# A change to a kernel

A Trainium2 kernel in raw Bass. Each change is traced through the code before it is run; then its result is given, and at the end why.

## The inputs

From the reference program:

~~~python
D_MODEL = 1024
BATCH = 1
SEQ = 512
DEPTH = 1
D_MIX = D_MODEL
DA_HEADS = 4
DA_HEAD_DIM = 64
DA_VAL_DIM = 2 * DA_HEAD_DIM
DA_QK = DA_HEADS * 2 * DA_HEAD_DIM
DA_WIDTH = DA_HEADS * DA_VAL_DIM
ML_HEADS = 4
ML_HEAD_DIM = (D_MIX - DA_WIDTH) // ML_HEADS
ML_WIDTH = ML_HEADS * ML_HEAD_DIM
ML_CONV = 4
ML_CHUNK = 64
IN_SPLITS = (DA_QK, DA_QK, DA_WIDTH, ML_WIDTH, ML_WIDTH, ML_WIDTH, ML_WIDTH, ML_HEADS, ML_HEADS)
N_IN = sum(IN_SPLITS)
MEM_LEN = 256
X_HEADS = 4
X_HEAD_DIM = D_MODEL // X_HEADS
N_GROUPS = 4
EXPERTS_PER_GROUP = 8
N_EXPERTS = N_GROUPS * EXPERTS_PER_GROUP
TOP_K = 2
D_EXPERT = 512
MOE_BLOCK = 128
Q_BLOCK = 128
ROPE_THETA = 10000.0
EPS = 1e-6
DEPTH_2 = 2
N_A = DEPTH_2 // 2
N_B = DEPTH_2 - N_A
CONV_CH = D_MODEL
CONV_W = 3
HEAD_DIM = 64
N_HEADS = D_MODEL // HEAD_DIM
N_KV_HEADS = 4
GROUP = N_HEADS // N_KV_HEADS
WINDOW = 128
BLOCK = 128
ROT_DIM = HEAD_DIM // 4
ROPE_THETA_2 = 500000.0
NEG_INF = -1e30
_drawn_inputs = setup_inputs
def setup_inputs(seed=0):
    out = dict(first_inputs(seed))
    for name, value in second_inputs(seed + 1).items():
        if name != "x":
            out[name + "_2"] = value
    return out
def setup_inputs(seed=0):
    import zlib
    import numpy as np
    out = dict(_drawn_inputs(seed))
    spreads = {}
    factors = {'ml_conv_b': 2.809,
     'ml_norm_g': 2.915,
     'norm_x_g': 4.585,
     'norm_mem_g': 5.724,
     'b_router_group': 3.744,
     'b_router_expert': 4.88,
     'ln_a_2': 2.677,
     'ln_kv_2': 8.0,
     'k_norm_2': 8.0,
     'ln_b_2': 8.0,
     'q_norm_2': 8.0,
     'sinks_2': 64.0}
    for name, (base, spread) in spreads.items():
        noise = np.random.default_rng([zlib.crc32(name.encode()), seed]).standard_normal(out[name].shape)
        drawn = base * np.exp(spread * noise) if base else spread * noise
        out[name] = jnp.asarray(drawn.astype(out[name].dtype))
    for name, factor in factors.items():
        out[name] = (out[name] * factor).astype(out[name].dtype)
    return out
~~~

## The kernel

This version passes the check below. Parts that the changes do not touch are left out, as marked.

~~~python
import math
from contextlib import ExitStack
import numpy as np
import concourse.bass as bass
from concourse import mybir
F32 = mybir.dt.float32
F32R = mybir.dt.float32r
BF16 = mybir.dt.bfloat16
I32 = mybir.dt.int32
U32 = mybir.dt.uint32
ALU = mybir.AluOpType
ACT = mybir.ActivationFunctionType
AX = mybir.AxisListType
P = 128
D = 1024
SEQ = 512
NT = SEQ // P
KD = D // P
MEM = 256
MT = MEM // P
HEADS = 4
# ... lines 22 to 38 left out
ROT = 16
CHUNK = 4096
HALF = CHUNK // 2
GATE_M = 36
CONST_COLS = [("ident", P), ("mask_qk", P), ("mask_kq", P), ("rot", P), ("before", P), ("ones", P),
              ("slot_row", P), ("item_row", ITEMS), ("tok_col", NT), ("band", 2 * P),
              ("cos2", NT * ROT // 2), ("sin2", NT * ROT // 2), ("half_col", 1)]
CONST_AT = {}
# ... lines 47 to 51 left out
def shape_constants():
    c = np.zeros((P, CONST_N), np.float32)
    def put(name, a):
        at, n = CONST_AT[name]
        c[:, at:at + n] = np.asarray(a, np.float32).reshape(P, n)
    i = np.arange(P)
    put("ident", np.eye(P))
# ... lines 59 to 76 left out
    rows = lambda a: a.reshape(NT, P, ROT // 2).transpose(1, 0, 2).reshape(P, -1)
    put("cos2", rows(np.cos(ang)))
    put("sin2", rows(np.sin(ang)))
# ... lines 80 to 87 left out
def first_plan():
# ... lines 89 to 140 left out
    closed = [what for what, _ in plan]
    opened = list(closed)
    early = [("wo", 0, t) for t in range(NT)]
    for what in early:
        opened.remove(what)
    at = opened.index(("y_t", 4))
    opened[at:at] = early
    late = [("wo", 1, t) for t in range(NT)]
    for what in late:
        opened.remove(what)
    at = opened.index(("mem_t", 0))
    opened[at:at] = [("skip", t) for t in range(NT)] + late
    return opened, closed, dict(plan)
def cross_out(i):
# ... lines 155 to 161 stand in the diff
            if half or name != "c":
# ... lines 163 to 169 stand in the diff
                opened.append(what)
                by[what] = engine
            if closes:
                closed.append(what)
    turned = lambda t: [("x5_t", t, b) for b in range(2)]
    uses("dve", [("wa", 0, t) for t in range(NT)], closes=False)
    for t in range(NT):
        uses("dve", [("wa", 1, t)], closes=False)
        closed += [("wa", 0, t), ("wa", 1, t)]
        if t >= 1:
            uses("dve", turned(t - 1))
    uses("act", [("kv", t) for t in range(NT - 1)], closes=False)
    uses("dve", turned(NT - 1))
    uses("act", [("kv", NT - 1)], closes=False)
    closed += [("kv", t) for t in range(NT)]
# ... lines 185 to 201 left out
    return opened, closed, by
# ... lines 203 to 206 left out
class Use:
    def __init__(self, n, what, by, filled, after, of_engine):
        self.what, self.bank, self.by, self.opened = what, n % 8, by, n
        self.filled = filled
        self.after = after
        self.emptied = of_engine
def number(opened, closed, by, base, act0, dve0):
    assert sorted(str(what) for what in opened if what[0] != "skip") == sorted(map(str, closed))
    count, emptied = {"act": act0, "dve": dve0}, {}
    for what in closed:
        count[by[what]] += 1
        emptied[what] = count[by[what]]
    filled = {what: base + n + 1 for n, what in enumerate(closed)}
    uses = {}
    for n, what in enumerate(opened):
        if what[0] == "skip":
            continue
        last = opened[n - 8] if n >= 8 else None
        if last and last[0] == "skip":
            last = opened[n - 16]
        after = (by[last], emptied[last]) if last else None
# ... lines 228 to 235 left out
def build(nc, a, out):
# ... lines 237 to 239 left out
    V, _, _ = number(*second_plan(), n1, act1, dve1)
    ctx = ExitStack()
    with ctx:
        def sb(name, cols, dt=F32, parts=P):
            return ctx.enter_context(nc.sbuf_tensor(name, [parts, cols], dt))
        sems = {}
        def sem(name):
            if name not in sems:
                sems[name] = ctx.enter_context(nc.semaphore(name))
            return sems[name]
# ... lines 250 to 256 left out
        X = sb("X", NT * D)
        XN = region("XN", NT * D)
        HT = region("HT", KD * SEQ)
# ... lines 260 to 264 left out
        E = region("E", NT * SEQ)
# ... lines 266 to 271 left out
        bank = [ctx.enter_context(nc.psum_tensor(f"bank{i}", [P, 512], F32)) for i in range(8)]
        xn_dram = nc.dram_tensor("xn_dram", (2 * SEQ, 512), F32).ap()
        y_dram = nc.dram_tensor("y_dram", (4 * SEQ, 512), F32).ap()
        def const(name, rows=P):
            at, n = CONST_AT[name]
            return cst[0:rows, at:at + n]
        ident = const("ident")
        taken = [0]
        def col(n):
            at = taken[0]
            taken[0] += n
            assert taken[0] <= 1504
            return small[:, at:at + n]
# ... lines 285 to 292 left out
        ss, ms, root, rstd = col(80), col(80), col(80), col(80)
# ... lines 294 to 298 left out
        def f3(t, shape, at=0):
            n = int(np.prod(shape))
            v = t[:, at:at + n]
# ... lines 302 to 304 left out
        x_rows, xn, hT = f3(X, (NT, D)), f3(XN, (NT, D)), f3(HT, (KD, SEQ))
        w_gates = E[:, 1024:1024 + 8 * KD].rearrange("p (k n) -> p k n", k=KD)
        w_gates_split = [f3(E, (KD, GATE_M), 1152 + KD * GATE_M * s) for s in range(2)]
        cosT, sinT = E[:, 0:SEQ], E[:, SEQ:2 * SEQ]
# ... lines 309 to 314 left out
        e_buf = f3(E, (2, 2, SEQ))
# ... lines 316 to 326 left out
        mem_rows = f3(A1, (MT, D))
# ... lines 328 to 330 left out
        xqT, xkT, xv_rows = f3(A0, (KD, SEQ)), f3(B2, (KD, MEM)), f3(B0, (MT, D))
        xe = f3(E, (4, MEM))
        xn2, spare2 = f3(A0, (NT, D)), f3(B1, (2, D))
# ... lines 334 to 336 left out
        xg = [E[:, 0:512], E[:, 512:1024], B0[:, 1536:2048]]
        y_sb = [E[:, 1024:1536], E[:, 1536:2048]]
# ... lines 339 to 354 left out
        bank_filled = sem("bank_filled")
# ... lines 356 to 358 left out
        def then_own(eng, ins, step, n):
            n[0] += 1
            ins.then_inc(step, 1)
# ... lines 362 to 372 left out
        of_group = f3(E, (NT, GROUPS, PER_GROUP), 1280)
        of_choice, of_choice8 = f3(E, (2, NT, EXPERTS), 1280), f3(E, (2 * NT, EXPERTS), 1280)
# ... lines 375 to 379 left out
        cnt, nov, ovend, ovbase, zero32 = (E[:, 1024 + EXPERTS * n:1024 + EXPERTS * (n + 1)] for n in range(5))
        cnt_steps = f3(E, (EXPERTS, TILES - 1), 1536)
        rk_steps = f3(E, (2 * NT, TILES - 1), 1760)
        over_cmp = E[0:1, 1280:1280 + (OVER + 1) * EXPERTS]
        over_row = E[0:1, 1900:1900 + OVER + 1]
        y_back = [f3(XN if t < 2 else A0, (2, D), 2048 * (t % 2)) for t in range(NT)]
        g_fin, g_a_row = B0[:, 0:D], B0[:, D:2 * D]
        x3g = [y_back[t][:, 1, :] for t in range(NT)]
        cbuf, zbuf = f3(B2, (4, SEQ)), f3(B0, (4, SEQ))
        vbuf = f3(B1, (4, SEQ + CONV2 - 1))
        cacc = f3(E, (4, SEQ))
        xn5, spare5 = f3(E, (2, D)), f3(B2, (2, D))
        k_rows, v_rows2 = f3(B0, (NT * WKV, WD)), f3(B0, (NT, WKV * WD), NT * WKV * WD)
        q_rows = f3(XN, (NT, D))
        sq_buf = f3(E, (4, SEQ))
# ... lines 395 to 397 left out
        wpT = f3(E, (2, 2, 4 * P))
# ... lines 399 to 404 left out
        def add_chunk(name, src, us, last, by_half=True):
# ... lines 406 to 410 left out
        for n, name in enumerate(("mq", "mk", "mv", "mo")):
# ... lines 412 to 423 left out
        for n in range(2):
            for f, name in ((1, "c"), (2, "u"), (3, "z"), (0, "b")):
                add_chunk(f"{name}{n}", w_cols(w_a, D * f + 512 * n), V, (name, 4 * n + 3), name != "c" or n > 0)
# ... lines 427 to 431 left out
        for n in range(2):
            add_chunk(f"zz{n}", w_cols(w_b, D + 512 * n), V, ("zz", 4 * n + 3), n == 0)
# ... lines 434 to 440 left out
        def quarter(g, high):
            at = HALF * (g % 2)
            return f3(ring[(2 if high else 0) + g // 2 % 2], (4, 512), at)
# ... lines 444 to 474 left out
        def _(sp):
            consts_loaded = sem("consts_loaded")
            for t in range(NT):
                sp.dma_start(x_rows[:, t, :], a["x"][0, P * t:P * t + P, :]).then_inc(sem(f"x_loaded{t}"), 16)
# ... lines 479 to 545 left out
            for t in range(NT):
                for c in range(2):
                    src = y_dram.rearrange("(h r) n -> r h n", h=2)[512 * c + P * t:512 * c + P * t + P]
                    sp.dma_start(y_back[t][:, c, :].rearrange("p (h n) -> p h n", h=2), src)\
                      .then_inc(sem(f"y_back{t}"), 16)
                if t == 1:
                    sp.dma_start(g_fin, a["norm_final_g"].partition_broadcast(P)).then_inc(sem("g_fin_loaded"), 16)
# ... lines 553 to 557 left out
            for t in range(NT):
                for n in range(2):
                    wait_emptied(sp, V["wb", n, t])
                    sp.dma_start(out[0, P * t:P * t + P, 512 * n:512 * n + 512],
                                 x_rows[:, t, 512 * n:512 * n + 512]).then_inc(sem("out_stored"), 16)
            sp.wait_ge(sem("out_stored"), 16 * 2 * NT)
        @block.gpsimd
        def _(pool):
            more = sem("more_loaded2")
# ... lines 567 to 587 left out
            for dst, src in loads[:early]:
                pool.dma_start(dst, src, allow_slow_non_contiguous=True).then_inc(more, 16)
# ... lines 590 to 593 left out
            for dst, src in loads[early:]:
                pool.dma_start(dst, src, allow_slow_non_contiguous=True).then_inc(more, 16)
# ... lines 596 to 610 left out
            for t in range(NT):
                pool.dma_start(x_rows[:, t, :], a["x"][0, P * t:P * t + P, :]).then_inc(sem("x_again"), 16)
# ... lines 613 to 634 left out
            def gather_rows(q, s="xg_loaded", at=None):
                at = idx_g[q] if at is None else at
# ... lines 637 to 678 left out
            pool.nop().then_inc(sem("rows_stored"), 1)
# ... lines 680 to 688 left out
        def _(pe):
            done = [0]
            def fill(us, *what):
                u = us[what]
                assert u.opened == done[0], what
                done[0] += 1
                if u.after:
                    pe.wait_ge(emptied[u.after[0]], u.after[1])
                return bank[u.bank]
            def spin(o, n):
                for _ in range(n):
                    pe.matmul(o[:, 0:2 * P], ident, cst[:, 0:2 * P], start=True, stop=True)
# ... lines 701 to 722 left out
            def gemm_by_half(name, us, fills, n, lhs, rhs, second_half=None):
                c = chunk_no[name]
                part = weights(c)
                outs = [fill(us, *f)[:, 0:n] for f in fills]
# ... lines 727 to 745 left out
            def turn(us, name, src, ready):
                for k in range(KD):
                    o = fill(us, name, k)
                    for t in range(NT):
                        if k == 0:
                            pe.wait_ge(ready, t + 1)
                        last = pe.transpose(o[:, P * t:P * t + P], src[:, t, k:D:KD], ident)
# ... lines 753 to 756 left out
            outs = [fill(U, "qk", j)[:, :] for j in range(HEADS)]
            for k in range(KD):
                wait_emptied(pe, U["x_t", k])
                pe.wait_ge(sem("dq_split"), k + 1)
                for j, o in enumerate(outs):
# ... lines 762 to 778 left out
            for i in range(16 + 3):
                if i < 16:
                    h, qb = divmod(i, NT)
                    n = P * (qb + 1)
                    for m in range(2):
                        o = fill(U, "ds", i, m)
                        pe.wait_ge(sem("qk_rotated"), 5 + h)
                        r = slice(64 * m, 64 * m + 64)
# ... lines 787 to 795 left out
                if 2 <= i < 18:
# ... lines 797 to 799 left out
                    for kb in range(j % NT + 1):
                        last = pe.transpose(o[:, P * kb:P * kb + P], e_buf[:, j % 2, 0, P * kb:P * kb + P], ident)
# ... lines 802 to 811 left out
            for v, src in enumerate((g_bb, g_ex)):
                for t in range(NT):
                    last = pe.transpose(o[:, 16 * v + 4 * t:16 * v + 4 * t + 4], src[:, P * t:P * t + P],
                                        ident[0:HEADS, 0:HEADS])
# ... lines 816 to 820 left out
            def turn_y(m):
                o = fill(U, "y_t", m)
                pe.wait_ge(sem("y_rows_ready"), m + 1)
                for t in range(NT):
                    src = o_rows[:, t, m, :] if m < 4 else hm_rows[:, t, m - 4, :]
                    last = pe.transpose(o[:, P * t:P * t + P], src, ident)
# ... lines 827 to 847 left out
            def out_half(outs, n, t, h):
                part = weights(chunk_no[f"wo{n}"])
                for k in range(4 * h, 4 * h + 4):
                    last = passes(outs[t], lambda k: (yT[:, k, P * t:P * t + P], lowT[:, k, P * t:P * t + P]), part, k,
                                  k == 0, k == KD - 1)
                return last
            outs = [[fill(U, "wo", 0, t)[:, :] for t in range(NT)]]
            wait_emptied(pe, U["y_t", 3])
            wait_split(pe, chunk_no["wo0"], 0)
            for t in range(NT):
# ... lines 858 to 860 left out
                last = out_half(outs[0], 0, t, 0)
            last.then_inc(first_half_read, 1)
            done[0] += NT
            outs.append([fill(U, "wo", 1, t)[:, :] for t in range(NT)])
            wait_split(pe, chunk_no["wo1"], 0)
            for t in range(NT):
                last = out_half(outs[1], 1, t, 0)
# ... lines 868 to 870 left out
            for t in range(NT):
                out_half(outs[0], 0, t, 1).then_inc(bank_filled, 1)
            for k in range(KD // 2):
                o = fill(U, "mem_t", k)
                pe.wait_ge(sem("memn_ready"), MT)
                for kk in range(2):
                    for t in range(MT):
                        last = pe.transpose(o[:, MEM * kk + P * t:MEM * kk + P * t + P],
                                            mem_rows[:, t, 2 * k + kk:D:KD], ident)
                last.then_inc(bank_filled, 1)
            wait_split(pe, chunk_no["wo1"], 1)
            for t in range(NT):
                out_half(outs[1], 1, t, 1).then_inc(bank_filled, 1)
# ... lines 884 to 893 left out
            for i in range(16 + 4):
# ... lines 895 to 899 left out
                if 2 <= i < 18:
# ... lines 901 to 903 left out
                    for kt in range(MT):
                        last = pe.transpose(o[:, P * kt:P * kt + P], xe[:, j % 4, P * kt:P * kt + P], ident)
# ... lines 906 to 915 left out
            def turn_x2(t):
                pe.wait_ge(sem("x2n_ready"), t + 1)
                for b in range(2):
                    o = fill(U, "x2_t", t, b)
                    for k in range(4):
                        last = pe.transpose(o[:, P * k:P * k + P], xn2[:, t, 4 * b + k:D:KD], ident)
# ... lines 922 to 938 left out
            spin(o, 5)
            pe.wait_ge(sem("chosen_ready"), 1)
            def counted(c0, table, s0, s1, first=False, last=False):
                return pe.matmul(o[:, c0:c0 + EXPERTS * (s1 - s0)], const(table),
                                 selb[:, s0:s1, :].rearrange("p t e -> p (t e)"), start=first, stop=last,
                                 skip_group_check=True)
            counted(EXPERTS, "ones", 0, 4, first=True)
# ... lines 946 to 951 left out
            spin(o, 12)
# ... lines 953 to 957 left out
            def turn_rows(q, b):
                for k in range(4):
                    last = pe.transpose(bank[b][:, P * k:P * k + P], xg[q][:, k:512:4], ident)
                return last
            def hidden(b, slot, ready, half_done=None):
                for n, (hf, k) in enumerate((hf, k) for hf in range(2) for k in range(4)):
                    if k == 0:
                        ready(hf)
                    for j in range(2):
                        w = as_expert(slot[j], j)[:, hf, 512 * k:512 * k + 512]
                        last = pe.matmul(bank[2 + b][64 * j:64 * j + 64, :], xgT[b][:, k, hf, :], w,
# ... lines 969 to 972 left out
            def turn_gated(b):
                for k in range(4):
                    last = pe.transpose(bank[4 + b][:, SLOTS * k:SLOTS * k + SLOTS], gg[b][0:SLOTS, k:512:4],
                                        ident[0:SLOTS, 0:SLOTS])
                return last
            def down(b, slot):
                w = as_expert(slot[2], 2).rearrange("p (k n) -> p k n", k=4)
                for k in range(4):
                    for hf in range(2):
                        last = pe.matmul(bank[6 + b][64 * hf:64 * hf + 64, :], gT[b][:, k, :],
# ... lines 983 to 1009 left out
            spin(bank[0], 8)
# ... lines 1011 to 1024 left out
            with pe.If(n > 0):
                with pe.Fori(0, OVER) as k:
                    pe.wait_ge(sem("ov_xg_loaded0"), 16 * k + 16)
                    turn_rows(0, 0).then_inc(sem("ov_xg_turned"), 1)
                    pe.wait_ge(sem("ov_xgT_ready"), k + 1)
                    hidden(0, over_slot,
                           lambda h: pe.wait_ge(sem("ov_w_loaded"), 48 * k + 48)).then_inc(sem("ov_h_done"), 1)
                    pe.wait_ge(sem("consts_loaded"), 32)
                    pe.wait_ge(sem("ov_g_ready"), k + 1)
                    turn_gated(0).then_inc(sem("ov_g_turned"), 1)
                    pe.wait_ge(sem("ov_gT_ready"), k + 1)
                    down(0, over_slot).then_inc(sem("ov_y_done"), 1)
# ... lines 1037 to 1059 stand in the diff
                        last = passes(o[:, at], lambda k: part(k, P * j, P * j + P),
# ... lines 1061 to 1068 stand in the diff
            def half_rows(o, part, hi, lo, t, h):
                for k in range(4 * h, 4 * h + 4):
                    last = passes(o, lambda k: (hi[:, k, P * t:P * t + P], lo[:, k, P * t:P * t + P]), part, k,
                                  k == 0, k == KD - 1)
                return last
            def turn_tile(t):
                pe.wait_ge(sem("x5n_ready"), t + 1)
                for b in range(2):
                    o = fill(V, "x5_t", t, b)
                    for k in range(4):
                        last = pe.transpose(o[:, P * k:P * k + P], xn5[:, t % 2, 4 * b + k:D:KD], ident)
                    last.then_inc(bank_filled, 1)
            wa = [weights(chunk_no[f"wa{n}"]) for n in range(2)]
            outs = [fill(V, "wa", 0, t)[:, :] for t in range(NT)]
            pe.wait_ge(sem("y2_low_ready"), 4)
            wait_split(pe, chunk_no["wa0"], 0)
            for t in range(NT):
                last = half_rows(outs[t], wa[0], yT, y2_lo, t, 0)
# ... lines 1087 to 1089 left out
            for t in range(NT):
                half_rows(outs[t], wa[0], yT, y2_lo, t, 1).then_inc(bank_filled, 1)
# ... lines 1092 to 1099 left out
            outs = []
            for t in range(NT):
                if t == NT - 1:
                    turn_tile(t)
                outs.append(fill(V, "kv", t)[:, :])
                wait_emptied(pe, V["x5_t", t, 1])
                last = half_rows(outs[t], kv, hT, lowT, t, 0)
            last.then_inc(first_half_read, 1)
            wait_split(pe, chunk_no["kv"], 1)
            for t in range(NT):
                half_rows(outs[t], kv, hT, lowT, t, 1).then_inc(bank_filled, 1)
# ... lines 1111 to 1114 left out
            for g in range(WKV):
                o = fill(V, "k_t", g)
                for t in range(NT):
                    last = pe.transpose(o[:, P * t:P * t + P], k_dup[:, t, P * g:P * g + P], ident)
                last.then_inc(bank_filled, 1)
            pe.wait_ge(sem("q2_ready"), 1)
            for p in range(8):
                o = fill(V, "q_t", p)
                for t in range(NT):
                    last = pe.transpose(o[:, P * t:P * t + P], q_rows[:, t, P * p:P * p + P], ident)
# ... lines 1125 to 1133 left out
            for i in range(16 + 4):
                if i < 16:
                    nb, g = divmod(i, WKV)
                    k0, n = (P * (nb - 1), 2 * P) if nb else (0, P)
                    outs = [fill(V, "ws", i, hh) for hh in range(2)]
                    mask = band16[:, 2 * P - n:].unsqueeze(1).to_broadcast([P, 2, n])
                    for hh in range(2):
                        pe.matmul(outs[hh][:, 0:2 * n].rearrange("p (r k) -> p r k", r=2), ident16, mask,
                                  start=True, stop=False, skip_group_check=True)
                    for pr in range(2):
                        for hh in range(2):
                            r = slice(64 * hh, 64 * hh + 64)
                            last = pe.matmul(outs[hh][:, n * pr:n * pr + n], q2T[r, 2 * g + pr, P * nb:P * nb + P],
# ... lines 1147 to 1153 left out
                if 3 <= i < 19:
# ... lines 1155 to 1157 left out
                    for kt in window_tiles(j):
                        o = fill(V, "wp", j, kt)
                        for q in range(4):
                            c0 = P * (kt - (nb == 0))
                            last = pe.transpose(o[:, P * q:P * q + P], wS[j][:, q, c0:c0 + P], ident)
                        last.then_inc(bank_filled, 1)
                if i >= 4:
# ... lines 1165 to 1170 left out
                    for n, kt in enumerate(kts):
# ... lines 1172 to 1182 left out
        def _(act):
            done = emptied["act"]
            def filled(u):
                act.wait_ge(bank_filled, u.filled)
                return bank[u.bank]
            summed = [0]
            def sums(src, t, c, out_=None):
                n = summed[0]
                summed[0] += 1
                if out_ is None:
                    act.wait_ge(sem("ss_ready"), n - 1)
                    out_ = E[:, D * (n % 2):D * (n % 2) + D]
                act.activation(out_, src[:, t, :], ACT.Square, accum_out=ss[:, c:c + 1]).then_inc(sem("ss_ready"), 1)
            def sums_of(row, c):
                sums(row.unsqueeze(1), 0, c)
# ... lines 1198 to 1227 left out
            for t in range(NT):
                act.wait_ge(sem(f"x_loaded{t}"), 16)
                sums(x_rows, t, t, xn[:, t, :])
# ... lines 1231 to 1258 left out
            for i in range(16 + 3):
                if i < 16 and i % 4 == 0:
                    high_parts(("mk", "mv", "mo", "wo0")[i // 4])
                if i < 16:
# ... lines 1263 to 1267 left out
                    for m in range(2):
                        c = 2 * (i % 2) + m
                        o = filled(U["ds", i, m])
                        act.activation(e_buf[:, i % 2, m, 0:n], o[:, 0:n], ACT.Exp, bias=neg[:, c:c + 1],
                                       scale=DA_DIM ** -0.5, accum_out=zsum[:, c:c + 1]).then_inc(done, 1)
# ... lines 1273 to 1275 left out
                    elif i >= 12:
                        o = filled(U["proj", i])
                        act.activation(moT[:, i - 12, :], o[:, :], ACT.Copy).then_inc(done, 1)
                if i >= 3:
# ... lines 1280 to 1284 left out
                    act.activation(o[:, 0:P], o[:, 0:P], ACT.Square, accum_out=ss[:, 32 + j:33 + j]).then_inc(done, 1)
# ... lines 1286 to 1294 left out
            for h in range(HEADS):
# ... lines 1296 to 1310 left out
                elif h == 1:
                    high_half("wo1", 0)
                elif h == 2:
# ... lines 1314 to 1338 left out
            for t in range(NT):
                wait_emptied(act, U["wo", 1, t])
                sums(x_rows, t, 8 + t)
# ... lines 1342 to 1363 left out
            for i in range(16 + 4):
                if i in (4, 8):
                    high_half("xw1", i // 8)
                if i < 16:
# ... lines 1368 to 1372 left out
                    act.activation(xe[:, i % 4, :], o[:, 0:MEM], ACT.Exp, bias=neg[:, c:c + 1],
                                   accum_out=zsum[:, c:c + 1]).then_inc(done, 1)
# ... lines 1375 to 1378 left out
            for t in range(NT + 1):
                if t < NT:
                    wait_emptied(act, U["xw", 1, t])
                    sums(x_rows, t, 12 + t, spare2[:, t % 2, :])
# ... lines 1383 to 1391 left out
            def silu(b):
                return act.activation(sil[b][SLOTS:P, :], bank[2 + b][0:SLOTS, :], ACT.Silu)
            def gated_cols(b):
                return act.activation(gT[b], bank[4 + b][:, 0:4 * SLOTS].rearrange("p (k s) -> p k s", k=4), ACT.Copy)
            def pair(i, first=False):
                for b in range(2):
                    e = 2 * i + b
                    act.wait_ge(h_done, e + 1)
                    if not first:
# ... lines 1401 to 1403 left out
                    if not first:
# ... lines 1405 to 1413 left out
                with act.Fori(0, OVER) as k:
                    act.wait_ge(sem("ov_h_done"), k + 1)
                    silu(0).then_inc(sem("ov_silu_ready"), 1)
                    act.wait_ge(sem("ov_g_turned"), k + 1)
                    gated_cols(0).then_inc(sem("ov_gT_ready"), 1)
                    act.wait_ge(sem("ov_stored"), 16 * k + 16)
            high_parts("c0", "u0")
            act.activation(root[:, 79:80], ms[:, 79:80], ACT.Sqrt)
# ... lines 1422 to 1427 stand in the diff
            def high_x4(t):
                for b in range(2):
                    o = filled(V["x4_t", t, b])
                    act.activation(r32(hT[:, 4 * b:4 * b + 4, P * t:P * t + P]),
                                   o[:, :].rearrange("p (k q) -> p k q", k=4), ACT.Copy).then_inc(sem("high_ready"), 1)
            square_x3(0)
            square_x3(1)
# ... lines 1435 to 1445 stand in the diff
            high_x4(2)
            high_x4(3)
            for t in range(NT):
                act.wait_ge(sem("x4n_ready"), t + 1)
                act.activation(x_rows[:, t, :], x3g[t], ACT.Copy, scale=rstd[:, 16 + 2 * t:17 + 2 * t])\
                   .then_inc(sem("x4_ready"), 1)
            for n in range(2):
                js = range(4 * n, 4 * n + 4)
# ... lines 1454 to 1474 left out
            for t in range(NT):
                wait_emptied(act, V["wa", 1, t])
                sums(x_rows, t, 24 + t, spare5[:, t % 2, :])
# ... lines 1478 to 1485 left out
            for t in range(NT):
# ... lines 1487 to 1490 left out
                act.activation(sq_buf[:, t, 0:256], o[:, 0:256], ACT.Square).then_inc(done, 1)
            roots(0, 16)
            for n in range(2):
                high_parts(("q1", "zz0")[n])
                for t in range(NT):
# ... lines 1496 to 1498 left out
                    act.activation(sq_buf[:, t, :], o[:, :], ACT.Square).then_inc(done, 1)
# ... lines 1500 to 1509 left out
            act.activation(root[:, 78:79], ident[:, 0:1], ACT.Exp)
# ... lines 1511 to 1523 left out
            for i in range(16 + 5):
                if i < 16:
# ... lines 1526 to 1532 left out
                    for hh in range(2):
                        o = filled(V["ws", i, hh])
                        for pr in range(2):
                            q = 2 * hh + pr
                            c = 8 * (i % 2) + q
                            last = act.activation(wS[i][:, q, :], o[:, n * pr:n * pr + n], ACT.Exp,
                                                  bias=neg[:, c:c + 1], scale=WD ** -0.5, accum_out=zsum[:, c:c + 1])
# ... lines 1540 to 1556 left out
        def _(dve):
            done = emptied["dve"]
            def filled(u):
                dve.wait_ge(bank_filled, u.filled)
                return bank[u.bank]
            def own(ins):
                then_own(dve, ins, dve_step, dve_n)
            ss_total, ms_total = [0], [0]
            def rstds(n_sums, spans):
                ss_total[0] += n_sums
                ms_total[0] += 1
                if n_sums:
                    dve.wait_ge(sem("ss_ready"), ss_total[0])
                for c0, c1, width in spans:
                    last = dve.tensor_scalar(ms[:, c0:c1], ss[:, c0:c1], 1.0 / width, EPS, ALU.mult, ALU.add)
# ... lines 1572 to 1574 left out
            def normalise(c0, ready):
                for t in range(NT):
                    dve.tensor_scalar(xn[:, t, :], x_rows[:, t, :], rstd[:, c0 + t:c0 + t + 1], None, ALU.mult)\
# ... lines 1578 to 1589 left out
            for t in range(NT):
                rstds(1, [(t, t + 1, D)])
                dve.tensor_scalar(xn[:, t, :], x_rows[:, t, :], rstd[:, t:t + 1], None, ALU.mult)\
# ... lines 1593 to 1596 left out
            for s in range(2):
                own(dve.tensor_scalar(r32(w_gates_split[s]), ident[:, 0:GATE_M].unsqueeze(1).to_broadcast([P, KD, GATE_M]),
                                      0.0, None, ALU.mult))
            for g in range(2):
                src, at = w_gates[:, :, 4 * g:4 * g + 4], slice(32 * g, 32 * g + 4)
                own(dve.tensor_copy(r32(w_gates_split[0][:, :, at]), src))
                last = dve.tensor_tensor(r32(w_gates_split[1][:, :, at]), src, r32_read(w_gates_split[0][:, :, at]), ALU.subtract)
# ... lines 1604 to 1606 left out
            for g, dst in enumerate((g_i, g_f)):
                rows = slice(32 * g, 32 * g + HEADS)
                last = dve.tensor_scalar(dst, o[rows, :], gate_b[rows, g:g + 1], None, ALU.add)
# ... lines 1610 to 1646 left out
            for i in range(16 + 2):
                if i < 16:
# ... lines 1649 to 1655 left out
                    for m in range(2):
                        last = dve.tensor_reduce(mx[:, c + m:c + m + 1], bank[U["ds", i, m].bank][:, 0:n], AX.X, ALU.max)
# ... lines 1658 to 1690 left out
            dve.tensor_scalar(ms[:, 32:48], ss[:, 32:48], 1.0 / P, EPS, ALU.mult, ALU.add).then_inc(sem("ms_ready"), 1)
# ... lines 1692 to 1718 left out
            def head_rows(h):
# ... lines 1720 to 1726 left out
                for qb in range(NT):
                    dve.tensor_scalar(hm_rows[:, qb, h, :], bank[U["mh", h, qb].bank][:, 0:P], recip[:, qb:qb + 1], None,
# ... lines 1729 to 1754 left out
            own(dve.tensor_scalar(ss[:, 48:64], mv[:, 1:32:2], float(P), None, ALU.mult))
# ... lines 1756 to 1771 left out
            rstds(MT, [(NT, NT + MT, D)])
# ... lines 1773 to 1775 left out
            def add_row(name, n, t):
                o = filled(U[name, n, t])
                v = x_rows[:, t, 512 * n:512 * n + 512]
                dve.tensor_tensor(v, o[:, :], v, ALU.add).then_inc(done, 1)
            dve.wait_ge(sem("x_again"), 16 * NT)
            for t in range(NT):
                add_row("wo", 0, t)
# ... lines 1783 to 1791 left out
            for t in range(NT):
                add_row("wo", 1, t)
            rstds(NT, [(8, 8 + NT, D)])
# ... lines 1795 to 1823 left out
            for t in range(NT):
                add_row("xw", 0, t)
# ... lines 1826 to 1828 left out
            for t in range(NT + 2):
                if t < NT:
                    add_row("xw", 1, t)
# ... lines 1832 to 1838 left out
                if t < NT:
                    rstds(1, [(12 + t, 13 + t, D)])
                    dve.tensor_scalar(xn2[:, t, :], x_rows[:, t, :], rstd[:, 12 + t:13 + t], None, ALU.mult)\
# ... lines 1842 to 1853 left out
            first, second = ea[:, 0:NT], ea[:, NT:2 * NT]
# ... lines 1855 to 1858 left out
            first_max(el, PER_GROUP, most_1, first, tmp_e)
            own(dve.tensor_tensor(tmp_e, columns(PER_GROUP), over(first, PER_GROUP), ALU.is_equal))
            own(dve.scalar_tensor_tensor(el, tmp_e, NEG, el, ALU.mult, ALU.add))
            first_max(el, PER_GROUP, most_2, second, tmp_e)
            for v in (first, second):
# ... lines 1864 to 1927 left out
            def rows_cols(b):
                g = g_xh.rearrange("p (h k) -> p k h", h=2).unsqueeze(3).to_broadcast([P, 4, 2, SLOTS])
                return dve.tensor_tensor(xgT[b], bank[b][:, :].rearrange("p (k h s) -> p k h s", k=4, h=2), g, ALU.mult)
            def gate_up(b):
                return dve.tensor_tensor(gg[b][0:SLOTS, :], sil[b][SLOTS:P, :], bank[2 + b][SLOTS:P, :], ALU.mult)
            def weigh(b, e):
                return dve.tensor_scalar(y_sb[b], bank[6 + b][:, :], tab_w[:, bass.ds(e, 1)], None, ALU.mult)
            def step_cols(i, b, first=False):
                e = 2 * i + b
                dve.wait_ge(sem("xg_turned"), e + 1)
                if not first:
                    dve.wait_ge(sem("h_done"), e - 1)
                rows_cols(b).then_inc(sem("xgT_ready"), 1)
            def step_gate(i, b, first=False):
                e = 2 * i + b
                dve.wait_ge(sem("silu_e_ready"), e + 1)
                if not first:
                    dve.wait_ge(sem("g_turned"), e - 1)
                gate_up(b).then_inc(sem("g_ready"), 1)
            def step_weigh(i, b, first=False):
                e = 2 * i + b
                dve.wait_ge(sem("y_done"), e + 1)
                if not first:
                    dve.wait_ge(sem(f"y_stored{b}"), 16 * i)
                weigh(b, e).then_inc(sem("y_ready"), 1)
            def pair(i, first, last, second=False):
                step_cols(i, 1, first)
                step_gate(i, 0, first)
                if not first:
# ... lines 1957 to 1959 left out
                step_gate(i, 1, first)
                step_weigh(i, 0, first)
# ... lines 1962 to 1988 left out
                    last = dve.tensor_tensor(r32(lo), lo, r32_read(hi), ALU.subtract)
                last.then_inc(w_split_dve, 1)
            def add_back(t):
                dve.wait_ge(sem(f"y_back{t}"), 32)
                own(dve.tensor_tensor(x_rows[:, t, :], x_rows[:, t, :], y_back[t][:, 0, :], ALU.add))
                dve.tensor_tensor(x_rows[:, t, :], x_rows[:, t, :], y_back[t][:, 1, :], ALU.add)\
                   .then_inc(sem("x3_ready"), 1)
            def scale_final(t):
# ... lines 1997 to 2005 stand in the diff
                   .then_inc(sem("ms_ready"), 1)
                ms_total[0] += 1
                dve.wait_ge(sem("root_ready"), ms_total[0])
                own(dve.reciprocal(rstd[:, c:c + 2], root[:, c:c + 2]))
                dve.wait_ge(sem("g_a_row_loaded"), 16)
                dve.wait_ge(sem("x3g_ready"), t + 1)
                dve.scalar_tensor_tensor(y_back[t][:, 0, :], x3g[t], rstd[:, c + 1:c + 2], g_a_row, ALU.mult, ALU.mult)\
                   .then_inc(sem("x4n_ready"), 1)
            def low_x4(t):
                for b in range(2):
                    o = filled(V["x4_t", t, b])
                    wait_high()
                    at = (slice(None), slice(4 * b, 4 * b + 4), slice(P * t, P * t + P))
                    dve.tensor_tensor(r32(lowT[at]), o[:, :].rearrange("p (k q) -> p k q", k=4), r32_read(hT[at]),
                                      ALU.subtract).then_inc(done, 1)
            summed = ss_total[0]
# ... lines 2022 to 2032 stand in the diff
            for n in range(2):
                js = range(4 * n, 4 * n + 4)
                for j in js:
                    v, acc = vbuf[:, j % 4, :], cacc[:, j % 4, :]
                    w = lambda tap: conv_w2[:, KD * tap + j:KD * tap + j + 1]
                    o = filled(V["u", j])
                    wait_emptied(dve, V["c", j])
                    dve.tensor_tensor(v[:, CONV2 - 1:], o[:, :], cbuf[:, j % 4, :], ALU.mult).then_inc(done, 1)
# ... lines 2041 to 2055 left out
            def low_tile(t):
                for b in range(2):
                    o = filled(V["x5_t", t, b])
                    wait_high()
                    at = (slice(None), slice(4 * b, 4 * b + 4), slice(P * t, P * t + P))
                    dve.tensor_tensor(r32(lowT[at]), o[:, :].rearrange("p (k q) -> p k q", k=4), r32_read(hT[at]),
                                      ALU.subtract).then_inc(done, 1)
            for t in range(NT):
                for n in range(2):
                    o = filled(V["wa", n, t])
                    v = x_rows[:, t, 512 * n:512 * n + 512]
                    dve.tensor_tensor(v, o[:, :], v, ALU.add).then_inc(done, 1)
                rstds(1, [(24 + t, 25 + t, D)])
                if t >= 2:
                    dve.wait_ge(bank_filled, V["x5_t", t - 2, 1].filled)
                dve.tensor_scalar(xn5[:, t % 2, :], x_rows[:, t, :], rstd[:, 24 + t:25 + t], None, ALU.mult)\
# ... lines 2072 to 2078 left out
            own(dve.tensor_copy(ident16, ident))
# ... lines 2080 to 2084 left out
            for t in range(NT):
                wait_emptied(dve, V["kv", t])
                dve.tensor_reduce(ss[:, WKV * t:WKV * t + WKV], sq_buf[:, t, 0:256].rearrange("p (g d) -> p g d", d=WD),
# ... lines 2088 to 2112 left out
            for n in range(2):
                for h in range(2):
                    low_half(("q1", "zz0")[n], h)
                for t in range(NT):
                    wait_emptied(dve, V["q", n, t])
                    c = 16 + WH * t + 8 * n
                    dve.tensor_reduce(ss[:, c:c + 8], sq_buf[:, t, :].rearrange("p (h d) -> p h d", d=WD), AX.X, ALU.add)\
# ... lines 2120 to 2124 left out
            rope(qh, WH, E)
            dve.nop().then_inc(sem("q2_ready"), 1)
# ... lines 2127 to 2138 left out
            def add_out(n, t):
                o = filled(V["wb", n, t])
                v = x_rows[:, t, 512 * n:512 * n + 512]
# ... lines 2142 to 2200 left out
def kernel(**inputs):
# ... lines 2202 to 2210 left out
    out = nc.dram_tensor("out_0", (1, SEQ, D), F32, kind="ExternalOutput").ap()
# ... lines 2212 to 2214 left out
~~~

## The check

Each version is built for the chip and then run in the instruction-level simulator with its race detector on. The run must end, and the outputs must be finite and agree with the reference within bounds. A version can fail by a data race, a semaphore race, a deadlock, NaN or inf, wrong values, a read of memory that it has not written, or a refusal by the build. The simulator fills memory that was never written with NaN and refuses most reads of bytes that still belong to an earlier tile. The race detector takes semaphore waits and drains, with what follows from them, as order. Queue order serves between TensorE's matmuls and transposes, except in the row-tile case below; on another engine it does not order a compute instruction's write after an earlier compute instruction's read, whatever the distance. It also counts as data races, when nothing orders them, two engines on one PSUM bank and 32-partition quadrant, reads included; two matmuls from different row tiles of one tiling mode into one bank and quadrant; and two Pool instructions in which different Q7 cores both read or both write the same 16 partitions, the cores being counted from each operand's start partition. A wait on an engine's compute instruction covers its earlier compute instructions. Most reads of SBUF or PSUM bytes last written under another tensor's name are refused, padding included.

## Change 1, to the kernel above

~~~diff
--- before.py
+++ after.py
@@ -155,7 +155,8 @@
     h, d = divmod(i - 2, NT)
     return (h - 1, d) if h >= 1 and d < 2 else None
 def second_plan():
-    first = [(("x4_t", t, b), "dve") for t in range(NT) for b in range(2)]
+    rows = lambda name, ts: [((name, t, b), "dve") for t in ts for b in range(2)]
+    first = rows("x4_t", (0, 1)) + rows("x3", (2, 3)) + rows("x4_t", (2, 3))
     plan = [(("c", j), "act") for j in range(4)]
     for half in range(2):
         for name, by in (("c", "act"), ("u", "dve"), ("z", "act"), ("b", "dve")):
@@ -163,7 +164,7 @@
                 plan += [((name, j), by) for j in range(4 * half, 4 * half + 4)]
     by = dict(first + plan)
     closed = [what for what, _ in first + plan]
-    opened = closed[0:4] + [("c", j) for j in range(4)] + closed[4:8] + closed[12:]
+    opened = closed[0:8] + [("c", j) for j in range(4)] + closed[8:12] + closed[16:]
     def uses(engine, whats, opens=True, closes=True):
         for what in whats:
             if opens:
@@ -1037,23 +1038,36 @@
                     pe.wait_ge(sem("ov_stored"), 16 * k + 16)
             pe.nop().then_inc(sem("pe_left_experts"), 1)
             done[0] = 0
-            def turn_x4(t):
-                for b in range(2):
-                    o = fill(V, "x4_t", t, b)
-                    if t == 0 and b == 0:
-                        pe.wait_ge(sem("x3_ready"), 1)
-                        spin(o, 9)
-                    pe.wait_ge(sem("x4n_ready"), t + 1)
+            def turn_x4(t, outs, more=0):
+                pe.wait_ge(sem("x4n_ready"), t + 1)
+                for b, o in enumerate(outs):
                     for k in range(4):
                         last = pe.transpose(o[:, P * k:P * k + P], y_back[t][:, 0, 4 * b + k:D:KD], ident)
-                    last.then_inc(bank_filled, 1)
-            turn_x4(0)
-            turn_x4(1)
+                    last.then_inc(bank_filled, 1 + more * b)
+            first_turned = [[fill(V, "x4_t", t, b) for b in range(2)] for t in range(2)]
+            summed_rows = {t: [fill(V, "x3", t, b) for b in range(2)] for t in (2, 3)}
+            def add_row(t, row, first=False, last=False):
+                for b, o in enumerate(summed_rows[t]):
+                    ins = pe.matmul(o[:, :], ident, row[:, 512 * b:512 * b + 512], start=first, stop=last)
+                return ins
+            def add_rows_back(t):
+                pe.wait_ge(sem(f"y_back{t}"), 32)
+                add_row(t, y_back[t][:, 0, :])
+                add_row(t, y_back[t][:, 1, :], last=True).then_inc(sem("x3_summed"), 1)
+            for t in (2, 3):
+                add_row(t, x_rows[:, t, :], first=True)
+            pe.wait_ge(sem("x3_ready"), 1)
+            spin(first_turned[0][0], 7)
+            add_rows_back(2)
+            turn_x4(0, first_turned[0])
+            add_rows_back(3)
+            turn_x4(1, first_turned[1], 4)
             outs = [fill(V, "c", j) for j in range(4)]
             part = chunk("c0")
-            spin(outs[0], 4)
+            spin(outs[0], 2)
             for h in range(2):
                 wait_emptied(pe, V["x4_t", 2 * h + 1, 1])
+                turned = [fill(V, "x4_t", t, b) for t in (2, 3) for b in range(2)] if h == 0 else []
                 at = slice(2 * P * h, 2 * P * h + 2 * P)
                 for j, o in enumerate(outs):
                     for k in range(KD):
@@ -1061,8 +1075,8 @@
                                       lambda k: (hT[:, k, at], lowT[:, k, at]), k, k == 0, k == KD - 1)
                     if h == 1:
                         last.then_inc(bank_filled, 1)
-                    elif j % 2 == 1:
-                        turn_x4(2 + j // 2)
+                    elif j in (1, 2):
+                        turn_x4(j + 1, turned[2 * j - 2:2 * j])
             for n in range(2):
                 for name in ("cuzb" if n else "uzb"):
                     to_cols(f"{name}{n}", V, [(name, 4 * n + m) for m in range(4)], hT, lowT)
@@ -1422,6 +1436,14 @@
             def square_x3(t):
                 act.wait_ge(sem("x3_ready"), t + 1)
                 sums(x_rows, t, 16 + t)
+            def square_x3_summed(t):
+                act.wait_ge(sem("x3_summed"), t - 1)
+                for b in range(2):
+                    n = summed[0]
+                    summed[0] += 1
+                    act.wait_ge(sem("ss_ready"), n - 1)
+                    act.activation(E[:, D * (n % 2):D * (n % 2) + 512], bank[V["x3", t, b].bank][:, :], ACT.Square,
+                                   accum_out=ss[:, 16 + t + 48 * b:17 + t + 48 * b]).then_inc(sem("ss_ready"), 1)
             def square_x3g(t):
                 act.wait_ge(sem("x3g_ready"), t + 1)
                 sums_of(x3g[t], 20 + t)
@@ -1435,11 +1457,11 @@
             for t in range(2):
                 square_x3g(t)
                 roots(16 + 2 * t, 18 + 2 * t)
+            square_x3_summed(2)
             high_x4(0)
             high_x4(1)
-            square_x3(2)
+            square_x3_summed(3)
             square_x3g(2)
-            square_x3(3)
             roots(20, 22)
             square_x3g(3)
             roots(22, 24)
@@ -1997,9 +2019,22 @@
                 dve.wait_ge(sem("g_fin_loaded"), 16)
                 dve.wait_ge(sem("x3_ready"), t + 1)
                 dve.tensor_tensor(x3g[t], x_rows[:, t, :], g_fin, ALU.mult).then_inc(sem("x3g_ready"), 1)
+            def scale_summed(t):
+                for b in range(2):
+                    o = filled(V["x3", t, b])
+                    at = slice(512 * b, 512 * b + 512)
+                    dve.wait_ge(sem("ss_ready"), summed + (5, 7)[t - 2] + b)
+                    last = dve.tensor_tensor(x3g[t][:, at], o[:, :], g_fin[:, at], ALU.mult)
+                    if b == 0:
+                        last.then_inc(done, 1)
+                own(last)
+                dve.nop().then_inc(done, 1)
+                dve.nop().then_inc(sem("x3g_ready"), 1)
             def normalise_x4(t):
                 c = 16 + 2 * t
-                dve.wait_ge(sem("ss_ready"), summed + (3, 4, 6, 8)[t])
+                dve.wait_ge(sem("ss_ready"), summed + (3, 4, 9, 10)[t])
+                if t >= 2:
+                    own(dve.tensor_tensor(ss[:, 16 + t:17 + t], ss[:, 16 + t:17 + t], ss[:, 64 + t:65 + t], ALU.add))
                 own(dve.tensor_scalar(ms[:, c:c + 1], ss[:, 16 + t:17 + t], 1.0 / D, EPS, ALU.mult, ALU.add))
                 own(dve.tensor_scalar(ms[:, c + 1:c + 2], ss[:, 20 + t:21 + t], 1.0 / D, None, ALU.mult))
                 dve.scalar_tensor_tensor(ms[:, c + 1:c + 2], ms[:, c:c + 1], EPS, ms[:, c + 1:c + 2], ALU.mult, ALU.add)\
@@ -2022,11 +2057,11 @@
             for h in range(2):
                 low_half("c0", h)
             for step, t in ((add_back, 0), (add_back, 1), (scale_final, 0), (scale_final, 1), (normalise_x4, 0),
-                            (normalise_x4, 1), (add_back, 2), (low_x4, 0), (low_x4, 1), (scale_final, 2),
-                            (add_back, 3), (normalise_x4, 2), (scale_final, 3), (normalise_x4, 3), (low_x4, 2),
+                            (normalise_x4, 1), (low_x4, 0), (low_x4, 1), (scale_summed, 2),
+                            (scale_summed, 3), (normalise_x4, 2), (normalise_x4, 3), (low_x4, 2),
                             (low_x4, 3)):
                 step(t)
-            ss_total[0] += 2 * NT
+            ss_total[0] += 2 * NT + 2
             own(dve.memset(vbuf[:, :, 0:CONV2 - 1], 0.0))
             for h in range(2):
                 low_half("u0", h)
~~~

### Trace

1. Hunks in the diff's order.
 - `second_plan` adds four uses `x3` (t = 2, 3; b = 0, 1), emptied by DVE, and shifts the slices of `opened`.
 - PE: `turn_x4` takes opened banks. `add_row` and `add_rows_back` sum `x_rows`, `y_back[t][:,0]` and `y_back[t][:,1]` in PSUM. `x3_summed` is new, one bank_filled increment is 5, and the spins are shorter.
 - The c loop opens `turned` at h = 0 and turns after j = 1 and j = 2.
 - ACT: `square_x3_summed` reads the x3 banks and writes E and ss columns 18, 19, 66, 67. The order of squares changes.
 - DVE: `scale_summed` replaces add_back and scale_final for t = 2, 3. `normalise_x4` gets new constants and an add of two ss columns. `ss_total` grows by 10.

2. Bank numbering. `opened` runs x4_t(0,0)..(1,1) = 0..3, x3(2,0)..(3,1) = 4..7, c0..c3 = 8..11, x4_t(2,0)..(3,1) = 12..15. x3 therefore holds banks 4..7, c reuses 0..3, and the later x4_t reuse 4..7. `closed` has the first twelve, then c at 12..15, and `closed[16:]` resumes after c. The two lists hold the same items. PE calls fill for 0..3, 4..7, 8..11 and 12..15 in that order, so `u.opened == done[0]` holds.

3. bank_filled, relative to n1. turn_x4(0) adds 1 and 1 (2). turn_x4(1, ..., 4) adds 1 (3), then 1 + 4*1 = 5 (8). The x3 uses need 5..8 and x4_t(1,1) needs 4; the last jump meets all of them. Both add_rows_back calls stand earlier on PE, and matmuls complete in order. Tiles 2 and 3 then give 9..12, matching `closed`, before c at 13..16. Is an increment of 5 legal on a matmul? The Trainium skill's overview says compute semaphores go by 1, while its Bass-side wording permits 1 without forbidding more. No printed builder check refuses 5, so a small risk remains.

4. DVE `done`, relative to dve1. low_x4(0), low_x4(1) give 1..4. scale_summed(2) gives 5 on the b = 0 multiply and 6 on the nop; scale_summed(3) gives 7 and 8. low_x4(2), (3) give 9..12. These are the numbers computed from `closed`. Could the nop signal early? `own(last)` puts the b = 1 multiply on dve_step; whether then_own waits stands in left-out line 362, but every dependent use of `own` needs that wait. Completion of b = 1 covers b = 0, so the nops for done and x3g_ready follow both.

5. ss_ready, relative to `summed`. ACT: x3(0), x3(1), x3g(0), x3g(1) give 1..4; summed(2) gives 5, 6; summed(3) gives 7, 8; x3g(2) gives 9; x3g(3) gives 10. DVE waits (5,7)[t-2]+b, that is 5, 6, 7, 8, then 9 and 10 in normalise_x4. Each DVE read of bank 4..7 thus follows the ACT read of that same bank. When DVE reads bank 4, ACT may be in bank 5, a different bank. `ss_total += 2*NT + 2` is 10. The E halves alternate by n%2, and `wait_ge(ss_ready, n-1)` finishes the square two earlier.

6. ss columns. For t = 2, 16+t+48b gives 18 and 66; for t = 3, 19 and 67. DVE adds 18+66 and 19+67 after waits 9 and 10, by `own`, before ms reads the sum. The 80-column width holds them. The later q sums rewrite 66 and 67 on DVE, after that own wait.

7. Does anything cycle? ACT needs x3_summed 1 before high_x4(0); PE gives it before turn_x4(0), needing only y_back2 and x3_ready 1. x3_summed 2 comes before turn_x4(1). DVE scale_summed(2) needs bank_filled 5, met by turn_x4(1), which needs x4n_ready 2, issued earlier by DVE. ACT x3g(2) needs x3g_ready 3, given by scale_summed(2). roots(20,22) waits for normalise_x4(2), which needs ss_ready 9, already posted by ACT. roots(22,24) pairs the same way with wait 10. PE's `turned` fills need DVE 5..8, which do not depend on those fills. No cycle appears.

8. SBUF hazards. DVE writes x3g[2] = y_back[2][:,1,:] after bank_filled 8, which covers PE's reads of both halves. normalise_x4 writes half 0 later still. PE itself waits `y_back{t}` at 32, so both DMAs have landed, and that order passes on to DVE. x_rows[:, 2:4] is written last by the xw adds; PE has since waited x2n_ready. ACT overwrites these rows only after x4n_ready, by then past PE's reads. No printed reader wants the old sum in x_rows, and no printed wait needs x3_ready above 2; left-out lines cannot be judged.

9. Operands. ident times fp32 rows of 512 columns fills one 2 KiB bank. start is set only on x_rows, stop only on the second y_back half, and each group has its own bank, so first_mm clears no neighbour. spin writes bank 0 only. scale_summed has one PSUM input and one SBUF input, and ACT reads PSUM into SBUF; all are legal.

10. The earliest new PSUM write. `add_row(t, x_rows[:, t, :], first=True)` now precedes `pe.wait_ge(sem("x3_ready"), 1)`, the wait that formerly stood before any write here. Is every expert reader of banks 4..7 finished? Banks 4 and 5 are read by ACT `gated_cols`, and down needs gT, so PE has that order. Banks 6 and 7 are read by DVE `weigh` after y_done. With overflow, `wait_ge(ov_stored)` follows DVE's later weigh and covers them. Without overflow the printed lines show no PE wait on y_ready for experts 30 and 31; the deciding lines (983 to 1009, 1011 to 1024) are left out. An absent wait would be a race on banks 6 and 7, but its absence is not shown.

11. PE c loop. At h = 0, wait_emptied(x4_t,1,1) is DVE 4. turned[0:2] is used at j = 1 with t = 2, turned[2:4] at j = 2 with t = 3. At h = 1 the wait on x4_t(3,1) is DVE 12. Consistent.

12. Weighing. Counts of bank_filled, done, ss_ready and x3g_ready all agree, and no deadlock or wrong sum was found. The riskiest access is the early start matmul into banks 6 and 7; the ov_stored wait closes it only with overflow, and otherwise it rests on unseen lines. Next comes the increment of 5. The printed lines show no certain failure, so a pass is forecast, with a PSUM data race as the main alternative.

Verdict before the run: it passes the check (chance of passing: 64 in 100).

### Result

The version passed the check. It also gave the right result on a Trainium2 chip.

## Why change 1 passed

A near version failed with a semaphore race:

~~~text
SemaphoreRace: PE (I-4289) increments semaphore 103:bank_filled from 260 to 264 and is not ordered after Activation (I-7402)'s wait for it >= 257, which can be met by PE (I-4270) (incremented it to 257) and also by this update: on hardware the wait may pass after either.
~~~

From that version to this one:

~~~diff
--- before.py
+++ after.py
@@ -1039,10 +1039,10 @@
             pe.nop().then_inc(sem("pe_left_experts"), 1)
             done[0] = 0
-            def turn_x4(t, outs):
+            def turn_x4(t, outs, more=0):
                 pe.wait_ge(sem("x4n_ready"), t + 1)
                 for b, o in enumerate(outs):
                     for k in range(4):
                         last = pe.transpose(o[:, P * k:P * k + P], y_back[t][:, 0, 4 * b + k:D:KD], ident)
-                    last.then_inc(bank_filled, 1)
+                    last.then_inc(bank_filled, 1 + more * b)
             first_turned = [[fill(V, "x4_t", t, b) for b in range(2)] for t in range(2)]
             summed_rows = {t: [fill(V, "x3", t, b) for b in range(2)] for t in (2, 3)}
@@ -1062,6 +1062,5 @@
             turn_x4(0, first_turned[0])
             add_rows_back(3)
-            turn_x4(1, first_turned[1])
-            pe.nop().then_inc(bank_filled, 4)
+            turn_x4(1, first_turned[1], 4)
             outs = [fill(V, "c", j) for j in range(4)]
             part = chunk("c0")
@@ -2025,5 +2024,5 @@
                     o = filled(V["x3", t, b])
                     at = slice(512 * b, 512 * b + 512)
-                    dve.wait_ge(sem("ss_ready"), summed + (5, 8)[t - 2] + b)
+                    dve.wait_ge(sem("ss_ready"), summed + (5, 7)[t - 2] + b)
                     last = dve.tensor_tensor(x3g[t][:, at], o[:, :], g_fin[:, at], ALU.mult)
                     if b == 0:
~~~

The delicate place is how `bank_filled` crosses four `x3` uses that no PE instruction signals one by one. `closed` holds 12 uses before `c`, so the count must rise by 4 beyond the four increments of the first turns.

The kernel puts the extra 4 on the last transpose of tile 1, by `1 + more * b` with `more=4`: n1+3 becomes n1+8. That increment fires when this transpose completes, and TensorE matmuls complete in order. It therefore cannot precede the transpose that brings the count to n1+1, and both `add_rows_back` sums are finished before it.

The near version used `pe.nop().then_inc(bank_filled, 4)`. The message gives its step as 260 to 264 and an Activation wait for 257. With n1 = 256 that wait is `high_x4(0)`, b = 0, likely, as the message gives only ids. The PSUM skill page states the rule: a nop is a sequencer instruction, may increment while earlier matmuls are in flight, and is no completion signal. So its 4 could meet the wait for 257 before the bank was filled.

The changed `ss_ready` wait is no part of this race.

The trace in hindsight. The forecast was right. Step 3 decided it: it counted the jump to 8 and rested it on matmuls completing in order, which is what the near version's nop lost. It never asked whether the extra 4 could meet the earlier waits for n1+1 to n1+3, so its reason is incomplete. Step 3's doubt whether 5 is legal on a transpose is settled by the build, the simulator and the chip run. Step 10 rested on left-out lines for banks 6 and 7; the pass reports no race there, but the ordering line remains unprinted. Step 4 rested partly on the unprinted rest of `own`.

To carry over. When one TensorE semaphore step must cover several uses, check that the larger increment is attached to the last matmul or transpose, or to a drain after it, and not to a trailing nop with no covering wait or drain before it, and test it against every lower wait value, not only the highest.
